# A change to a kernel

A Trainium2 kernel in raw Bass. Each change is traced through the code before it is run; then its result is given, and at the end why.

## The inputs

From the reference program:

~~~python
D_MODEL = 1024
BATCH = 1
SEQ = 512
DEPTH = 1
DEC_BATCH = 8
DEC_SEQ = 4
PAST_LEN = 4096
PAGE_SIZE = 128
CONF_DIM = D_MODEL // 2
CONF_KW = 31
SSM_DINNER = D_MODEL
SSM_HEADDIM = 64
SSM_HEADS = SSM_DINNER // SSM_HEADDIM
SSM_GROUPS = 2
SSM_DSTATE = 128
SSM_KW = 4
SSM_CHUNK = 128
SSM_CONV_DIM = SSM_DINNER + 2 * SSM_GROUPS * SSM_DSTATE
GMLP_DIM = D_MODEL // 2
GMLP_GROUPS = 4
GMLP_CHUNK = 128
D_FF = 2816
FFN_KW = 3
N_BRANCH = 3
EPS = 1e-6
IN_DIM = 2 * CONF_DIM + SSM_DINNER + SSM_CONV_DIM + SSM_HEADS + 2 * GMLP_DIM
kernel_name = "hybrid_conformer_ssd_gmlp_decoder_step"
~~~

The reference program's inputs, by name, type and shape:

~~~text
x_prompt: float32 [1, 512, 1024]
x_sample: float32 [8, 4, 1024]
state_conv_a: float32 [1, 8, 30, 512]
state_ssm: float32 [1, 8, 16, 64, 128]
state_conv_ssm: float32 [1, 8, 3, 1536]
state_conv_ffn: float32 [1, 8, 2, 2816]
norm1_g: float32 [1, 1024]
w_in: float32 [1, 1024, 4624]
w_gate: float32 [1, 1024, 3072]
b_gate: float32 [1, 3072]
conf_conv_w: float32 [1, 31, 512]
conf_conv_b: float32 [1, 512]
conf_ln_g: float32 [1, 512]
conf_ln_b: float32 [1, 512]
conf_w_out: float32 [1, 512, 1024]
ssm_conv_w: float32 [1, 4, 1536]
ssm_conv_b: float32 [1, 1536]
ssm_dt_bias: float32 [1, 16]
ssm_a_log: float32 [1, 16]
ssm_d: float32 [1, 16]
ssm_norm_g: float32 [1, 1024]
ssm_w_out: float32 [1, 1024, 1024]
gmlp_ln_g: float32 [1, 512]
gmlp_ln_b: float32 [1, 512]
gmlp_w_s: float32 [1, 4, 128, 128]
gmlp_b_s: float32 [1, 4, 128]
gmlp_w_out: float32 [1, 512, 1024]
w_o: float32 [1, 1024, 1024]
norm2_g: float32 [1, 1024]
ffn_w_up: float32 [1, 1024, 5632]
ffn_conv_w: float32 [1, 3, 2816]
ffn_conv_b: float32 [1, 2816]
ffn_w_down: float32 [1, 2816, 1024]
final_norm_g: float32 [1024]
~~~

## The kernel

This version passes the check below. Parts that the changes do not touch are left out, as marked.

~~~python
from contextlib import ExitStack
import numpy as np
import concourse.bass as bass
from concourse import mybir
F32 = mybir.dt.float32
F32R = mybir.dt.float32r
ACT = mybir.ActivationFunctionType
ALU = mybir.AluOpType
P = 128
D, SEQ, NB, TS = 1024, 512, 8, 4
SMP = NB * TS
TOK = SEQ + SMP
HALF = TOK // 2
KD = D // P
CONF, CKW = 512, 31
HEADS, HD, STATE, SKW, XBC = 16, 64, 128, 4, 1536
FF, FKW = 2816, 3
NF = FF // P
FFA = 12
FFB = NF - FFA
CH = 128
NCH = SEQ // CH
EPS = 1e-6
SLOTS = 4
WARM = (24, 2, 3, 8)
SAMPLES_AFTER = (0, 0, 0, 1, 1, 2, 2, 2)
H0_BUFS = 4
# ... lines 28 to 34 stand in the diff
ELEM = KD * P
PHASES = [
    ("A", 2, (8, 8, 8, 8), 1),
    ("VU", 2, (8, 8, 8, 8), 1),
    ("X", 3, (8, 8, 8, 8), 1),
    ("G2", 4, (8, 4, 8, 4), 1),
    ("G0", 4, (8, 4, 8, 4), 1),
    ("Z", 2, (8, 8, 8, 8), 1),
    ("G1", 4, (8, 8, 8, 8), 1),
    ("WO", 2, (8, 8, 8, 8), 1),
    ("U1", 6, (8, 8, 8, 8), 1),
    ("D1", 4, (6, 6, 6, 6), 2),
    ("U2", 5, (8, 8, 8, 8), 1),
    ("D2", 4, (5, 5, 5, 5), 2),
]
class Phase:
    def __init__(self, name, quads, kb, per_block, quad0, pair0):
        self.name, self.quads, self.kb, self.per_block = name, quads, kb, per_block
        self.quad0, self.pair0 = quad0, pair0
        self.pairs_per_quad = 2 // per_block
    def pair(self, i, s):
        if self.per_block == 2:
            return i + self.pair0
        return i * 2 + (self.pair0 + s // 2)
    def acc(self, s):
        return s // 2 if self.per_block == 2 else s % 2
def phases():
    out, q, p = {}, 0, 0
    for name, quads, kb, per_block in PHASES:
        out[name] = Phase(name, quads, kb, per_block, q, p)
        q += quads
        p += quads * (2 // per_block)
    return out
PARAM_BLOCKS = [("norm1_g", KD), ("b_gate", 3 * KD), ("conf_w", 4 * CKW), ("conf_b", 4), ("conf_ln_g", 4),
                ("conf_ln_b", 4), ("ssm_w", 12 * SKW), ("ssm_b", 12), ("ssm_g", KD), ("ssm_d", KD),
                ("gmlp_ln_g", 4), ("gmlp_ln_b", 4), ("norm2_g", KD), ("ffn_w", NF * FKW), ("ffn_b", NF),
                ("final_g", KD)]
PARAM_AT, _n = {}, 0
for _name, _k in PARAM_BLOCKS:
    PARAM_AT[_name] = _n
    _n += _k
N_PARAM = _n
def line(k):
    return k - 1 + SEQ + NB * (k - 1 + TS)
def loop(e, lo, hi, body):
    if hi - lo == 1:
        body(lo)
    elif hi > lo:
        with e.Fori(lo, hi) as i:
            body(i)
# ... lines 85 to 94 left out
def build(nc, ins, outs):
    ph = phases()
    order = [x[0] for x in PHASES]
    with ExitStack() as ctx:
        def sb(name, shape, dt=F32):
            return ctx.enter_context(nc.sbuf_tensor(name, shape, dt))
        sems = {}
        def sem(name):
            if name not in sems:
                sems[name] = ctx.enter_context(nc.semaphore(name))
            return sems[name]
# ... lines 106 to 113 left out
        mixed = sb("mixed", [P, KD, TOK])
        ca = sb("ca", [P, 4, TOK])
        temps = sb("temps", [P, 6, 576])
# ... lines 117 to 131 left out
        with ExitStack() as early:
            part0, part1, part2 = (early.enter_context(nc.sbuf_tensor(f"part{n}", [P, 8 * TOK], F32))
                                   for n in range(3))
        branch = sb("branch", [P, 24, TOK], F32R)
# ... lines 136 to 148 left out
        v_sb = mixed[:, 0:4]
        (line_a,) = carve(part1, (P, 4, line(CKW)))
        vnat, ws_t, bs, ws_s = carve(part2, (P, 5, CONF), (P, 4, CH), (P, 4, CH), (SMP, 4, SMP))
        (h_chunk,) = carve(part0, (P, NCH, D))
# ... lines 153 to 158 left out
        z_s = vnat[:, 0].rearrange("p (a n) -> p a n", n=SMP)[:, 0:KD]
# ... lines 160 to 168 left out
        def T(r, n=TOK):
            return temps[:, r, 0:n]
        dt_rows = temps[0:HEADS, 5, 0:TOK]
# ... lines 172 to 174 left out
        misc = ctx.enter_context(nc.psum_tensor("misc", [P, 4, 512], F32))
# ... lines 176 to 225 left out
        def split_hi(act, p, i, s):
            n = p.kb[s] * P
            act.wait_ge(w_landed[s], i * 16 + (p.quad0 + 1) * 16)
            act.activation(w_split[:, s, 0, 0:n], w_raw[:, s, 0:n], ACT.Copy).then_inc(w_hi[s], 1)
# ... lines 230 to 324 left out
        def _(sp):
# ... lines 326 to 331 left out
            for j in range(4):
                sp.dma_start(samples(line_a[:, j], CKW - 1 + SEQ, CKW)[:, :, 0:CKW - 1],
# ... lines 334 to 353 left out
            for j in range(4):
                sp.dma_start(outs["conv_a_p"][:, j], line_a[:, j, SEQ:SEQ + CKW - 1]).then_inc(sem("stored_a"), 16)
                sp.dma_start(outs["conv_a_s"][:, j], samples(line_a[:, j], CKW - 1 + SEQ, CKW)[:, :, TS:])\
# ... lines 357 to 402 left out
        def _(pool):
# ... lines 404 to 415 left out
            def history(hist, f, par, k, conv, taps, done):
                wait(pool, conv, f * taps - taps)
                pool.tensor_copy(samples(temps[:, par], k - 1 + SEQ, k)[:, :, 0:k - 1], pick(hist, f)).then_inc(done, 1)
            def tails(tail, f, par, k, done):
                n = k - 1
                dst = pick(tail, f)
                pool.tensor_copy(dst[:, 0:n], temps[:, par, SEQ:SEQ + n]).then_inc(done, 1)
                pool.tensor_copy(dst[:, n:].rearrange("p (b t) -> p b t", b=NB),
                                 samples(temps[:, par], n + SEQ, k)[:, :, TS:]).then_inc(done, 1)
            pool.memset(eps[:, :], EPS).then_inc(sem("eps_set"), 1)
            pool.memset(temps[0:64, 5, 0:TOK], 0.0).then_inc(sem("rows_zero"), 1)
            pool.memset(line_a[:, :, 0:CKW - 1], 0.0).then_inc(sem("zeros_a"), 1)
# ... lines 428 to 438 left out
            pool.memset(temps[:, 0:2, 0:SKW - 1], 0.0).then_inc(sem("zeros_x"), 1)
            def merge(name, n0):
                p = ph[name]
                def work(i, r):
# ... lines 443 to 447 left out
                    pool.tensor_tensor(pick(mixed, j), pick(mixed, j), T(2), ALU.add).then_inc(sem("merged"), 1)
# ... lines 449 to 469 left out
            pool.memset(temps[:, 0:2, 0:FKW - 1], 0.0).then_inc(sem("zeros_f"), 1)
# ... lines 471 to 486 left out
        def _(act):
            def hi_blocks(name, n, src, dst):
                for j in range(n):
                    act.wait_ge(sem(name + "_f32"), j + 1)
                    act.activation(dst(j), src(j), ACT.Copy).then_inc(sem(name + "_hi"), 1)
# ... lines 492 to 507 left out
            hi_blocks("n1", KD, norm_block, lambda j: h_split[:, j, 0])
            split_hi(act, ph["A"], 0, 2)
            split_hi(act, ph["A"], 0, 3)
            def evac_a(i, s):
                if s % 2 == 0:
                    wait(act, acc_free[1], 2 * i + s // 2 - 1)
                    act.activation(halves(T(s // 2)), acc(0), ACT.Sigmoid).then_inc(acc_free[0], 1)
            act_phase(act, "A", evac_a, unroll=True)
            def evac_vu(i, s):
                a = s % 2
                act.activation(halves((v_sb if i == 0 else u_sb)[:, s]), acc(a), ACT.Gelu_apprx_tanh)\
                    .then_inc(acc_free[a], 1)
            act_phase(act, "VU", evac_vu, unroll=True)
            def to_line(a, r, k):
                for n, (src, dst) in enumerate(zip(acc_pieces(a), line_pieces(temps[:, r], k))):
                    ins_ = act.activation(dst, src, ACT.Copy)
                ins_.then_inc(acc_free[a], 1)
            def silu_x(j):
                cv = temps[:, 2 + j % 2]
                act.wait_ge(sem("x_conv"), (SKW - 1) * (j + 1))
                act.activation(xbc[:, j, 0:SEQ], cv[:, 0:SEQ], ACT.Silu, bias=param("ssm_b", j))
                act.activation(xbc[:, j, SEQ:TOK].rearrange("p (b t) -> p b t", b=NB),
                               conv_pieces(cv, SKW)[2], ACT.Silu, bias=param("ssm_b", j)).then_inc(sem("xbc_done"), 1)
            def evac_x(i, s):
                b = 4 * i + s
                wait(act, sem("x_conv"), (SKW - 1) * (b - 1))
                if b < 2:
                    act.wait_ge(acc_free[1], 4)
                act.activation(tail_x[:, b].rearrange("p (g t) -> p g t", g=NB + 1), acc_tails(s % 2, SKW), ACT.Copy)\
                    .then_inc(sem("tail_x"), 1)
                act.activation(samples(temps[:, s % 2], SKW - 1 + SEQ, SKW)[:, :, 0:SKW - 1], hist_x[:, b], ACT.Copy)
                to_line(s % 2, s % 2, SKW)
                act.wait_ge(acc_free[s % 2], ph["X"].pair(i, s) + 1)
                if b < 2:
                    act.wait_ge(sem("zeros_x"), 1)
                n = line(SKW) - SKW + 1
                act.activation(T(2 + s % 2, n), temps[:, s % 2, 0:n], ACT.Copy, scale=param("ssm_w", b * SKW))\
                    .then_inc(sem("x_first"), 1)
            def beside_x(i, s):
                b = 4 * i + s
                if b >= 1:
                    silu_x(b - 1)
                if b == 1:
                    root("gl", CONF)
                if b == 2:
                    act.wait_ge(sem("dt_sum"), 1)
                    act.activation(dt_rows[:, 0:SEQ], misc[0:HEADS, 2], ACT.Copy)
                    act.activation(dt_rows[:, SEQ:TOK], misc[0:HEADS, 1, 0:SMP], ACT.Copy).then_inc(sem("dt_rows"), 1)
                if b == 5:
                    act.wait_ge(sem("dt_abs"), 1)
# ... lines 558 to 569 stand in the diff
            def gmlp_hi(g):
                act.wait_ge(sem("gm_f32"), g + 1)
                act.activation(branch[:, gmlp_at(g)[0]], u_sb[:, g], ACT.Copy).then_inc(sem("gm_hi"), 1)
            act.wait_ge(sem("hist_landed"), 32)
            act_phase(act, "X", evac_x, unroll=True, between=beside_x)
            silu_x(11)
            def evac_branch(name, g, n0):
                def evac(i, s):
                    j = i * 2 + s // 2
                    if s % 2 == 0:
                        if g == 2:
                            wait(act, acc_free[1], ph["G2"].pair0 + j - 1 if j >= 2 else 0)
                        else:
                            wait(act, sem("merged"), j + (n0 - 1))
                        act.activation(halves(T(s // 2)), acc(0), ACT.Sigmoid,
                                       bias=param("b_gate", i * 2 + (8 * g + s // 2))).then_inc(acc_free[0], 1)
                    elif g != 2:
                        wait(act, sem("merged"), j + n0)
                        act.activation(halves(T(2)), acc(1), ACT.Copy).then_inc(acc_free[1], 1)
                return evac
            def beside_g2(i, s):
                if (i, s) == (0, 2):
                    act.wait_ge(sem("to_end_arg"), 2)
                    act.activation(small[:, TO_END], small[:, TO_END], ACT.Exp).then_inc(sem("dec_exp"), 1)
                    act.activation(small[:, DECAY, 0:NCH * HEADS], small[:, TOTAL, 0:NCH * HEADS], ACT.Exp)\
                        .then_inc(sem("dec_exp"), 1)
                if (i, s) == (0, 2):
                    act.wait_ge(sem("a_turned"), 1)
                    act.activation(a_split[0:HEADS, 0:SEQ], misc[0:HEADS, 2], ACT.Copy)
                    act.activation(a_split[0:HEADS, SEQ:TOK], misc[0:HEADS, 3, 256:256 + SMP], ACT.Copy)\
                        .then_inc(sem("a_hi"), 1)
                if (i, s) == (2, 0):
                    root("cf", CONF)
                if (i, s) in ((2, 2), (2, 3)):
                    for j in (2 * s - 4, 2 * s - 3):
                        act.wait_ge(sem("cf_scaled"), j + 1)
                        act.wait_ge(sem("stored_a"), 16 * 8)
                        act.activation(ca[:, j], ca[:, j], ACT.Silu, bias=param("conf_ln_b", j))\
                            .then_inc(sem("cf_f32"), 1)
                        act.wait_ge(sem("cf_f32"), j + 1)
                        act.activation(branch[:, conf_at(j)[0]], ca[:, j], ACT.Copy).then_inc(sem("cf_hi"), 1)
                if i == 3:
                    act.wait_ge(sem("cf_lo"), 4)
                    act.wait_ge(sem("xb_turned"), s + 1)
                    act.activation(bnat[:, s], misc[:, 2, 0:2 * STATE], ACT.Copy).then_inc(sem("bnat"), 1)
            act.wait_ge(sem("xbc_done"), 12)
            p = ph["G2"]
            ev = evac_branch("G2", 2, 0)
            for i in range(p.quads):
                act_quad(act, p, i, (p, i + 1) if i + 1 < p.quads else after(p), ev, beside_g2)
# ... lines 620 to 636 left out
            def beside_z(i, s):
                if (i, s) == (0, 1):
                    act.wait_ge(sem("xb_turned"), NCH + 1)
                    act.activation(b_stack[0:32], misc[0:SMP, 2, 0:2 * STATE], ACT.Copy)
                    act.activation(b_stack[32:64], misc[0:SMP, 2, 0:2 * STATE], ACT.Copy).then_inc(sem("bnat"), 1)
                if (i, s) == (0, 2):
                    act.wait_ge(sem("s_diff"), 1)
                    act.activation(temps[0:SMP, 4, 0:512], temps[0:SMP, 4, 0:512], ACT.Exp).then_inc(sem("s_exp"), 1)
                    act.activation(T(5, 512), misc[:, 0], ACT.Exp).then_inc(sem("s_exp"), 1)
                    act.wait_ge(sem("xw"), NCH + 1)
                    act.activation(xw_stack[0:32], xw_s, ACT.Copy)
                    act.activation(xw_stack[64:96], xw_s, ACT.Copy).then_inc(sem("xw_hi"), 1)
# ... lines 649 to 656 left out
            def merged_hi(blocks):
                for j in blocks:
                    act.wait_ge(sem("merged"), 9 + j)
                    act.activation(branch[:, mixed_at(j)[0]], mixed[:, j], ACT.Copy).then_inc(sem("mx_hi"), 1)
# ... lines 661 to 667 left out
            def up(name, f0):
                p = ph[name]
                def quad(i, ahead):
                    for r in range(2):
# ... lines 672 to 684 left out
                        act.activation(pick(branch, i * 2 + r), T(4 + r), ACT.Copy).then_inc(sem("f_hi"), 1)
# ... lines 686 to 699 left out
        def _(pe):
            def channel_sum(src, done):
                for half in range(2):
                    mm = pe.matmul(misc[:, half, 0:HALF], ones, src[:, tokens(half)], start=True, stop=True)
                mm.then_inc(done, 1)
            groups = [(h * HALF + o, n) for h in range(2) for o, n in ((0, P), (P, P), (HALF - P, HALF - 2 * P))]
            def token_sum(src):
                for c, (t0, _) in enumerate(groups):
                    mm = pe.matmul(misc[:, 3, c:c + 1], src[:, t0:t0 + P], ones[:, 0:1], start=True, stop=True)
                mm.then_inc(sem("rms_sum"), 1)
            def keep_warm(n):
                for _ in range(n):
                    pe.matmul(misc[:, 2, 0:P], ones, ident, start=True, stop=True)
            def spread_rms(name):
                pe.wait_ge(sem("rms_inverse"), nth(name))
                for c, (t0, n) in enumerate(groups):
                    at = t0 % HALF + P - n
                    mm = pe.matmul(misc[:, c // 3, at:at + n], rms[:, 1, c:c + 1].to_broadcast([P, P]),
                                   ident[:, P - n:P], start=True, stop=True)
                mm.then_inc(sem("rms_spread"), 1)
            def lo_ready(name, slots=(0,)):
                def ready(s, k):
                    if s == slots[0]:
                        pe.wait_ge(sem(name + ("_lo", "_lo_odd")[k % 2]), k // 2 + 1)
                return ready
            def in_order(name, slots):
                def ready(s, k):
                    if s in slots:
                        pe.wait_ge(sem(name), k + 1 + slots[s])
                return ready
            pe.wait_ge(sem("consts_landed"), 16)
            keep_warm(WARM[0])
            pe.wait_ge(sem("n1_added"), KD - 1)
            token_sum(T(2))
            keep_warm(WARM[1])
            spread_rms("n1")
            keep_warm(WARM[2])
            p = ph["A"]
            pe_quad(pe, p, 0, h_rhs, lo_ready("n1"))
            pe_quad(pe, p, 1, h_rhs)
            def turn_dt():
                pe.wait_ge(sem("dt_rows"), 1)
                for c in range(NCH):
                    pe.transpose(misc[:, 2, c * HEADS:(c + 1) * HEADS], dt_rows[:, c * CH:(c + 1) * CH],
                                 ident[0:HEADS, 0:HEADS])
                pe.transpose(misc[0:SMP, 2, NCH * HEADS:(NCH + 1) * HEADS], dt_rows[:, SEQ:TOK],
                             ident[0:HEADS, 0:HEADS]).then_inc(sem("dt_raw"), 1)
            def turn_vn():
                pe.wait_ge(sem("vn_done"), 4)
                for c in range(NCH):
                    if c == 2:
                        pe.wait_ge(sem("dt_read"), 1)
# ... lines 752 to 757 stand in the diff
                mm.then_inc(sem("v_turned"), 1)
            def mix_tokens(pieces):
                pe.wait_ge(sem("vnat"), NCH + 1)
                pe.wait_ge(sem("ws_masked"), 2)
                for g in pieces:
                    b0 = 2 * (g % 2)
                    if g >= 2:
                        pe.wait_ge(sem("mix_read"), g - 1)
                    for c in range(NCH):
                        pe.matmul(misc[:, b0, c * CH:(c + 1) * CH], vnat[:, c, g * P:(g + 1) * P], ws_t[:, g],
                                  start=True, stop=True)
                    pe.matmul(misc[:, b0 + 1, 0:SMP], vnat[0:SMP, NCH, g * P:(g + 1) * P], ws_s[:, g],
                              start=True, stop=True).then_inc(sem("mix"), 1)
            n4 = NCH * HEADS
            def cumulate():
                pe.wait_ge(sem("adt"), 1)
                pe.wait_ge(sem("mix_read"), 4)
                pe.matmul(misc[:, 3, 0:n4], tri, small[:, ADT, 0:n4], start=True, stop=True)
                pe.matmul(misc[0:SMP, 3, n4:n4 + HEADS], mask_s[:, 0], small[0:SMP, ADT, n4:n4 + HEADS],
                          start=True, stop=True)
                pe.matmul(misc[:, 3, 80:80 + n4], ones, small[:, ADT, 0:n4], start=True, stop=True)
                pe.matmul(misc[0:SMP, 3, 80 + n4:160], mask_s[:, 1], small[0:SMP, ADT, n4:n4 + HEADS],
                          start=True, stop=True).then_inc(sem("cum"), 1)
            def turn_rows():
                pe.wait_ge(sem("to_end_arg"), 2)
                for c in range(NCH):
                    pe.transpose(misc[0:HEADS, 2, c * CH:(c + 1) * CH], small[:, A_CUM, c * HEADS:(c + 1) * HEADS],
                                 ident)
                pe.transpose(misc[0:HEADS, 3, 256:256 + SMP], small[0:SMP, A_CUM, n4:n4 + HEADS],
                             ident[0:SMP, 0:SMP]).then_inc(sem("a_turned"), 1)
            def turn_xb(c):
                if c == 0:
                    pe.wait_ge(sem("cf_scaled"), 4)
                    pe.wait_ge(sem("a_rows"), 1)
                elif c < NCH:
                    pe.wait_ge(sem("xdt"), 2 * c)
                    pe.wait_ge(sem("bnat"), c)
                rows, cols = (P, slice(c * CH, (c + 1) * CH)) if c < NCH else (SMP, slice(SEQ, TOK))
                for j in range(KD):
                    pe.transpose(misc[0:rows, j // 4, (j % 4) * P:(j % 4 + 1) * P], xbc[:, j, cols], ident)
                for g in range(2):
                    mm = pe.transpose(misc[0:rows, 2, g * P:(g + 1) * P], xbc[:, 8 + g, cols], ident)
                mm.then_inc(sem("xb_turned"), 1)
            def chunk_sum(c):
                if c == 0:
                    pe.wait_ge(sem("xdt"), 2 * NCH)
                    pe.wait_ge(sem("bnat"), NCH)
                pe.wait_ge(sem("xw"), c + 1)
                for g in range(2):
# ... lines 807 to 819 left out
            def spread(h):
                if h == 0:
                    pe.wait_ge(sem("cbm"), 2)
                if h >= 2:
                    pe.wait_ge(sem("a_exp"), h - 1)
                pe.matmul(misc[:, h % 2], head_of[0:48, h:h + 1].to_broadcast([48, P]), a_split[0:48, 0:SEQ],
                          start=True, stop=True).then_inc(sem("a_spread"), 1)
            def y_head(h):
                b0, rows = 2 + (h // 2) % 2, slice((h % 2) * HD, (h % 2 + 1) * HD)
                if h == 0:
                    pe.wait_ge(sem("chunk_state"), 2 * NCH)
                if h % 2 == 0 and h >= 4:
                    pe.wait_ge(sem("y_sum"), h // 2 - 1)
                pe.wait_ge(sem("mix_head"), h + 1)
                pe.wait_ge(sem("c_decayed"), h + 1)
                for c in range(NCH):
                    cols = slice(c * CH, (c + 1) * CH)
                    mm = pe.matmul(misc[rows, b0, cols], xdt[:, c, h * HD:(h + 1) * HD], T(4 + h % 2, SEQ)[:, cols],
                                   start=True, stop=(c == 0))
                    if c:
                        mm = pe.matmul(misc[rows, b0, cols], h_chunk[:, c - 1, h * HD:(h + 1) * HD],
                                       c_dec[:, h % 2, cols], start=False, stop=True)
                mm.then_inc(sem("y_head"), 1)
            def project_dt():
                pe.wait_ge(sem("dt_w"), 1)
                for k in range(KD):
                    for n, (wp, xp) in enumerate(((0, 0), (0, 1), (1, 0))):
                        for bank, cols in ((2, slice(0, SEQ)), (1, slice(SEQ, TOK))):
                            mm = pe.matmul(misc[0:HEADS, bank, 0:cols.stop - cols.start], w_dt_split[:, wp, k],
                                           h_split[:, k, xp, cols],
                                           start=(k == 0 and n == 0), stop=(k == KD - 1 and n == 2))
                mm.then_inc(sem("dt_sum"), 1)
            def beside_u(s):
                if s == 1:
                    pe.wait_ge(sem("gl_sum"), 1)
                    channel_sum(T(4), sem("gl_mean"))
            pe_quad(pe, ph["VU"], 0, h_rhs)
            pe_quad(pe, ph["VU"], 1, h_rhs, between=beside_u)
            def beside_x(i):
                def between(s):
                    if (i, s) == (0, 0):
                        pe.wait_ge(sem("gl_sq"), 1)
                        token_sum(T(4))
                    if (i, s) == (0, 1):
                        project_dt()
                    if (i, s) == (0, 3):
                        pe.wait_ge(sem("dt_rows"), 1)
                        spread_rms("gl")
                    if (i, s) == (1, 0):
# ... lines 869 to 874 stand in the diff
                        cumulate()
                return between
            for i in range(ph["X"].quads):
                pe_quad(pe, ph["X"], i, h_rhs, between=beside_x(i))
            def beside_g2(i):
                def between(s):
                    if (i, s) == (0, 1):
                        turn_rows()
                    if (i, s) == (1, 2):
                        pe.wait_ge(sem("cf_sum"), 1)
                        channel_sum(T(4), sem("cf_mean"))
                    if (i, s) == (2, 0):
                        pe.wait_ge(sem("a_rows"), 1)
                        pe.wait_ge(sem("cf_sq"), 1)
                        token_sum(T(4))
                    if (i, s) == (2, 1):
                        spread_rms("cf")
                    if i == 3:
                        turn_xb(s)
                return between
            p = ph["G2"]
            rhs = merge_rhs(gmlp_at)
            for i in range(p.quads):
                pe_quad(pe, p, i, rhs, in_order("gm_lo", {1: 0}) if i == 0 else None, beside_g2(i))
            heads = head_groups()
            def beside_g0(i):
                def between(s):
                    if i == 0:
                        chunk_sum(s)
                    if (i, s) == (1, 0):
                        cb_products()
                    k = 4 * i + s
                    for h in heads[k - 1] if k else ():
                        y_head(h)
                    for h in heads[k]:
                        spread(h)
                return between
            p = ph["G0"]
            rhs = merge_rhs(conf_at)
            for i in range(p.quads):
                pe_quad(pe, p, i, rhs, in_order("cf_lo", {1: 0}) if i == 0 else None, beside_g0(i))
            def turn_samples():
                pe.wait_ge(sem("a_exp"), HEADS)
                pe.wait_ge(sem("y_sum"), 8)
                turn_xb(NCH)
                for g in range(2):
                    mm = pe.matmul(misc[0:SMP, 3, g * SMP:(g + 1) * SMP], xbc[:, 8 + g, SEQ:TOK],
                                   xbc[:, 10 + g, SEQ:TOK], start=True, stop=True)
                mm.then_inc(sem("cb"), 1)
# ... lines 924 to 929 left out
            def y_new_tokens():
                pe.wait_ge(sem("s_mix"), 1)
                pe.wait_ge(sem("b_masked"), 1)
                for h in range(HEADS):
                    rows = slice((h % 2) * HD, (h % 2 + 1) * HD)
                    mm = pe.matmul(misc[rows, 2, 256 + (h // 2) * SMP:256 + (h // 2 + 1) * SMP], xdt_s[:, h * HD:(h + 1) * HD],
                                   temps[0:SMP, 4, h * SMP:(h + 1) * SMP], start=True, stop=True)
# ... lines 937 to 999 left out
        def _(dve):
# ... lines 1001 to 1003 left out
                ins_.then_inc(sem("dve_chain"), 1)
                dve.wait_ge(sem("dve_chain"), chained[0])
# ... lines 1006 to 1018 left out
                dve.reciprocal(rms[:, 1], rms[:, 0]).then_inc(sem("rms_inverse"), 1)
            def rstd(name):
                inverse(name)
                dve.wait_ge(sem("rms_spread"), nth(name))
            dve.wait_ge(sem("rows_zero"), 1)
            link(dve.tensor_copy(a_split[:, :], temps[0:64, 5, 0:TOK]))
            for j in range(1, KD):
                dve.wait_ge(sem("n1_sq"), j + 1)
                if j >= 2:
                    dve.wait_ge(sem("n1_added"), j - 1)
                dve.tensor_tensor(T(2), T(0) if j == 1 else T(2), T(j % 2), ALU.add).then_inc(sem("n1_added"), 1)
            rstd("n1")
            dve.wait_ge(sem("params_landed"), 16)
            def scaled(name):
                return lambda j: dve.scalar_tensor_tensor(out=halves(norm_block(j)), in0=halves(xbc[:, j]),
                                                          scalar=param(name, j), in1=stat, op0=ALU.mult, op1=ALU.mult)
            operand("n1", KD, scaled("norm1_g"), norm_block, h_parts)
            dve.wait_ge(sem("small_landed"), 16 * 6)
            dve.tensor_copy(head_of[:, :], heads_f32[:, :])
            link(dve.tensor_copy(w_dt_split[:, 0], w_dt[:, :, :]))
            dve.tensor_tensor(w_dt_split[:, 1], w_dt[:, :, :], w_dt_split[:, 0].bitcast(F32), ALU.subtract)\
                .then_inc(sem("dt_w"), 1)
            def lo(name, i, s):
                split_lo(dve, ph[name], i, s)
            order_next = {"A": ("VU", 0), "VU": ("X", 0), "X": ("G2", 0)}
            def lo_ahead(name, i, s):
                if i + 1 < ph[name].quads:
                    lo(name, i + 1, s)
                else:
                    lo(*order_next[name], s)
            next_tap = [0, 0, 0, 0]
            tap_at = [0, 0, 0, 0]
            last = [None]
            ready = [0]
            def conf_taps(n):
                for _ in range(n):
                    open_ = [b for b in range(ready[0]) if next_tap[b] < CKW]
                    if not open_:
                        return
                    b = min(open_, key=lambda b: (b == last[0], b // 2, next_tap[b]))
                    t, last[0] = next_tap[b], b
                    next_tap[b] += 1
                    w = param("conf_w", b * CKW + t)
                    src, dst = line_a[:, b, t:t + SEQ], ca[:, b, 0:SEQ]
                    if t == 0:
                        ins_ = dve.tensor_scalar(dst, src, w, param("conf_b", b), ALU.mult, ALU.add)
                    else:
                        dve.wait_ge(sem("dve_chain"), tap_at[b])
                        ins_ = dve.scalar_tensor_tensor(out=dst, in0=src, scalar=w, in1=dst,
                                                        op0=ALU.mult, op1=ALU.add)
# ... lines 1069 to 1075 stand in the diff
                w = params[:, PARAM_AT["conf_w"] + b * CKW:PARAM_AT["conf_w"] + (b + 1) * CKW]
                for t in range(TS):
                    ins_ = dve.tensor_tensor(products[:, :, t], ln[:, :, t:t + CKW],
                                             w.unsqueeze(1).to_broadcast([P, NB, CKW]), ALU.mult)
                link(ins_)
                new = ca[:, b, SEQ:TOK]
                link(dve.tensor_reduce(new.rearrange("p (b t) -> p b t", b=NB), products, mybir.AxisListType.X,
                                       ALU.add))
                chained[0] += 1
                dve.tensor_scalar(new, new, param("conf_b", b), None, ALU.add).then_inc(sem("dve_chain"), 1)
            dve.wait_ge(sem("zeros_a"), 1)
            dve.wait_ge(sem("hist_a_landed"), 64)
            for b in range(4):
                lo_ahead("A", b // 2, 2 * (b % 2))
                conf_taps(TAPS_A[0])
                dve.wait_ge(acc_full[1], b + 1)
                dve.wait_ge(acc_free[0], b + 1)
                for src, sig, dst in zip(acc_pieces(1), [T(b % 2)[:, 0:HALF], T(b % 2)[:, HALF:SEQ],
                                                         T(b % 2)[:, SEQ:].rearrange("p (b t) -> p b t", b=NB)],
                                         line_pieces(line_a[:, b], CKW)):
                    ins_ = dve.tensor_tensor(dst, src, sig, ALU.mult)
                ins_.then_inc(acc_free[1], 1)
                dve.wait_ge(acc_free[1], b + 1)
                ready[0] = b + 1
                lo_ahead("A", b // 2, 2 * (b % 2) + 1)
                conf_taps(TAPS_A[1])
            for s in range(SLOTS):
                lo_ahead("VU", 0, s)
                conf_taps(TAPS_V)
            def mask_mixes():
                dve.wait_ge(sem("gmlp_landed"), 16 * GMLP_LOADS)
                dve.tensor_tensor(ws_t, ws_t, tri.unsqueeze(1).to_broadcast([P, 4, CH]), ALU.mult)\
                    .then_inc(sem("ws_masked"), 1)
                dve.tensor_tensor(ws_s, ws_s, mask_s[:, 0].unsqueeze(1).to_broadcast([SMP, 4, SMP]), ALU.mult)\
                    .then_inc(sem("ws_masked"), 1)
            def x_conv(f):
                par, n = f % 2, line(SKW) - SKW + 1
                dve.wait_ge(sem("x_first"), f + 1)
                cv = T(2 + par, n)
                for t in range(1, SKW):
                    src, w = temps[:, par, t:t + n], param("ssm_w", f * SKW + t)
                    if t > 1:
                        conf_taps(1)
                        dve.wait_ge(sem("x_conv"), f * (SKW - 1) + t - 1)
                    dve.scalar_tensor_tensor(out=cv, in0=src, scalar=w, in1=cv, op0=ALU.mult, op1=ALU.add)\
                        .then_inc(sem("x_conv"), 1)
                lo_ahead("X", f // 4, f % 4)
            def four_sum(src, done):
                link(dve.tensor_tensor(T(4), src[:, 0], src[:, 1], ALU.add))
# ... lines 1125 to 1151 left out
                dve.memset(small[:, X_DT], 0.0).then_inc(sem("dve_chain"), 1)
                dve.wait_ge(sem("dve_chain"), chained[0])
# ... lines 1154 to 1180 left out
                                         op0=ALU.mult, op1=ALU.mult).then_inc(sem("adt"), 1)
            def gmlp_lo(g):
                dve.wait_ge(sem("gm_hi"), g + 1)
                dve.tensor_tensor(branch[:, gmlp_at(g)[1]], u_sb[:, g], branch[:, gmlp_at(g)[0]].bitcast(F32),
                                  ALU.subtract).then_inc(sem("gm_lo"), 1)
            def gmlp_mixed(g):
                b0 = 2 * (g % 2)
                dve.wait_ge(sem("mix"), g + 1)
                wait(dve, sem("gm_f32"), g)
                dve.tensor_tensor(T(4, SEQ).rearrange("p (c t) -> p c t", c=NCH),
                                  misc[:, b0].rearrange("p (c t) -> p c t", c=NCH),
                                  bs[:, g].unsqueeze(1).to_broadcast([P, NCH, CH]), ALU.add)
                dve.tensor_tensor(temps[:, 4, SEQ:TOK].rearrange("p (b t) -> p b t", b=NB),
                                  misc[:, b0 + 1, 0:SMP].rearrange("p (b t) -> p b t", b=NB),
                                  bs[:, g, 0:TS].unsqueeze(1).to_broadcast([P, NB, TS]), ALU.add)\
                    .then_inc(sem("mix_read"), 1)
                dve.wait_ge(sem("mix_read"), g + 1)
                dve.tensor_tensor(u_sb[:, g], u_sb[:, g], T(4), ALU.mult).then_inc(sem("gm_f32"), 1)
            def read_sums():
                dve.wait_ge(sem("cum"), 1)
                dve.tensor_copy(small[:, A_CUM, 0:n4], misc[:, 3, 0:n4])
                dve.tensor_copy(small[0:SMP, A_CUM, n4:], misc[0:SMP, 3, n4:n4 + HEADS])
                dve.tensor_copy(small[:, TOTAL, 0:n4], misc[:, 3, 80:80 + n4])
                link(dve.tensor_copy(small[0:SMP, TOTAL, n4:], misc[0:SMP, 3, 80 + n4:160]))
                chained[0] += 1
                dve.memset(small[:, TO_END, n4:], 0.0).then_inc(sem("dve_chain"), 1)
                dve.tensor_tensor(small[:, TO_END, 0:n4], small[:, TOTAL, 0:n4], small[:, A_CUM, 0:n4], ALU.subtract)\
                    .then_inc(sem("to_end_arg"), 1)
                dve.wait_ge(sem("dve_chain"), chained[0])
                dve.tensor_tensor(small[0:SMP, TO_END, n4:], small[0:SMP, TOTAL, n4:], small[0:SMP, A_CUM, n4:],
                                  ALU.subtract).then_inc(sem("to_end_arg"), 1)
            def split_rows():
                dve.wait_ge(sem("a_hi"), 1)
                dve.tensor_tensor(a_split[32:48, 0:SEQ], misc[0:HEADS, 2], a_split[0:HEADS, 0:SEQ].bitcast(F32),
                                  ALU.subtract)
                dve.tensor_tensor(a_split[32:48, SEQ:TOK], misc[0:HEADS, 3, 256:256 + SMP],
                                  a_split[0:HEADS, SEQ:TOK].bitcast(F32),
                                  ALU.subtract).then_inc(sem("a_rows"), 1)
            for s in range(SLOTS):
                lo_ahead("VU", 1, s)
                conf_taps(TAPS_U[s])
                if s == 0:
                    dve.wait_ge(acc_free[0], 6)
                    dve.wait_ge(acc_free[1], 6)
                    four_sum(v_sb, sem("gl_sum"))
                if s == 2:
                    center(v_sb, "gl")
            for f in range(12):
                x_conv(f)
# ... lines 1230 to 1238 stand in the diff
                    scale(v_sb, "gl", "gmlp_ln_g", sem("vn_scaled"))
                    dve.wait_ge(sem("vn_scaled"), 4)
                    for j in range(4):
                        dve.tensor_scalar(v_sb[:, j], v_sb[:, j], param("gmlp_ln_b", j), None, ALU.add)\
                            .then_inc(sem("vn_done"), 1)
# ... lines 1244 to 1256 stand in the diff
            def merge_first(j):
                p = ph["G2"]
                dve.wait_ge(acc_free[0], p.pair0 + j + 1)
                dve.wait_ge(acc_full[1], p.pair0 + j + 1)
                if j == 0:
                    dve.wait_ge(sem("v_turned"), NCH + 1)
                    dve.wait_ge(sem("stored_v"), 16)
                dve.tensor_tensor(halves(mixed[:, j]), acc(1), halves(T(j % 2)), ALU.mult).then_inc(acc_free[1], 1)
            def g2_slot(i, s):
                if s % 2:
                    merge_first(2 * i + s // 2)
                if i + 1 < ph["G2"].quads:
                    lo("G2", i + 1, s)
            read_sums()
            for i in range(2):
                for s in range(SLOTS):
                    g2_slot(i, s)
                    if (i, s) == (0, 3):
                        split_rows()
                    if (i, s) == (1, 1):
                        conf_taps(4 * CKW)
                        dve.wait_ge(sem("dve_chain"), chained[0])
                        four_sum(ca, sem("cf_sum"))
                    elif (i, s) == (1, 3):
                        center(ca, "cf")
                    else:
                        conf_taps(TAPS_G2)
            g2_slot(2, 0)
            inverse("cf")
            g2_slot(2, 1)
            scale(ca, "cf", "conf_ln_g", sem("cf_scaled"))
            g2_slot(2, 2)
            dve.wait_ge(sem("stored_a"), 16 * 8)
            def conf_lo(j):
                dve.wait_ge(sem("cf_hi"), j + 1)
                dve.tensor_tensor(branch[:, conf_at(j)[1]], ca[:, j], branch[:, conf_at(j)[0]].bitcast(F32),
                                  ALU.subtract).then_inc(sem("cf_lo"), 1)
            conf_lo(0)
            conf_lo(1)
            g2_slot(2, 3)
            conf_lo(2)
            conf_lo(3)
            def x_times_dt(c):
                rows = P if c < NCH else SMP
                dve.wait_ge(sem("xb_turned"), c + 1)
                for r in range(2):
                    dst = (xdt[:, c] if c < NCH else xdt_s)[:, r * 512:(r + 1) * 512]
                    dve.tensor_tensor(dst.rearrange("p (h d) -> p h d", h=8),
                                      misc[0:rows, r].rearrange("p (h d) -> p h d", h=8),
# ... lines 1306 to 1375 left out
            def y_times_z(b):
# ... lines 1377 to 1379 left out
                dve.tensor_copy(z_s[:, b], temps[:, b % 2, SEQ:TOK]).then_inc(sem("yz"), 1)
# ... lines 1381 to 1388 left out
            def sample_decays():
                mixs = temps[0:SMP, 4, 0:512]
# ... lines 1391 to 1440 left out
            for r in range(2):
                rows = slice(r * HD, (r + 1) * HD)
                ins_ = dve.tensor_tensor(ys[rows].rearrange("p (j i) -> p j i", j=KD),
                                         misc[rows, 2, 0:KD * SMP].rearrange("p (j i) -> p j i", j=KD),
                                         temps[rows, 5, 0:512].rearrange("p (j r i) -> p j r i", j=KD, r=2)[:, :, r],
# ... lines 1446 to 1456 left out
            for n in (4, 2, 1):
                dst = ys[:, 0:n * SMP] if n > 1 else temps[:, 2, SEQ:TOK]
# ... lines 1459 to 1474 left out
            for j in range(KD):
                dve.wait_ge(sem("mx_hi"), j + 1)
                dve.tensor_tensor(branch[:, mixed_at(j)[1]], mixed[:, j], branch[:, mixed_at(j)[0]].bitcast(F32),
# ... lines 1478 to 1489 left out
            def up(name, f0):
                p = ph[name]
                def quad(i):
                    for r in range(2):
# ... lines 1494 to 1498 left out
                        for t in range(FKW):
                            src, w = temps[:, r, t:t + n_out], param("ffn_w", i * (2 * FKW) + ((f0 + r) * FKW + t))
# ... lines 1501 to 1509 left out
                        for src, sil, dst in zip(acc_pieces(1), conv_pieces(temps[:, 2 + r], FKW),
# ... lines 1511 to 1544 left out
def kernel(**inputs):
# ... lines 1546 to 1598 left out
    shapes = {
        "y": (P, KD, TOK), "conv_a_p": (P, 4, CKW - 1), "conv_a_s": (P, 4, NB, CKW - 1),
# ... lines 1601 to 1625 left out
~~~

## The check

Each version is built for the chip and then run in the instruction-level simulator with its race detector on. The run must end, and the outputs must be finite and agree with the reference within bounds. A version can fail by a data race, a semaphore race, a deadlock, NaN or inf, wrong values, a read of memory that it has not written, or a refusal by the build. The simulator fills memory that was never written with NaN and refuses most reads of bytes that still belong to an earlier tile.

## Change 1, to the kernel above

~~~diff
--- before.py
+++ after.py
@@ -28,7 +28,7 @@
 TAPS_A = (7, 7)
 TAPS_V = 6
 TAPS_U = (3, 7, 0, 2)
-TAPS_X = (4, 4, 4, 4, 2, 3, 2, 4, 4, 2, 2, 4)
+TAPS_X = (5, 4, 5, 2, 3, 1, 3, 3, 2, 2, 1, 1)
 TAPS_G2 = 3
 GMLP_LOADS = 2 + NB
 HEADS_AFTER = (0, 0, 0, 0, 0, 1, 1, 2, 1, 2, 1, 2, 2, 1, 2, 1)
@@ -558,12 +558,12 @@
                     act.activation(small[:, EXPN], small[:, ABS], ACT.Exp, scale=-1.0).then_inc(sem("dt_exp"), 1)
                     act.activation(bias_rows[:, 1], bias_rows[:, 1], ACT.Exp).then_inc(sem("dt_exp"), 1)
                 if b == 6:
-                    for c in range(NCH + 1):
+                    for c in range(NCH):
                         act.wait_ge(sem("v_turned"), c + 1)
-                        if c < NCH:
-                            act.activation(vnat[:, c], misc[:, c], ACT.Copy).then_inc(sem("vnat"), 1)
-                        else:
-                            act.activation(vnat[0:SMP, c], misc[0:SMP, 0], ACT.Copy).then_inc(sem("vnat"), 1)
+                        act.activation(vnat[:, c], misc[:, c], ACT.Copy).then_inc(sem("vnat"), 1)
+                if b == 7:
+                    act.wait_ge(sem("v_turned"), NCH + 1)
+                    act.activation(vnat[0:SMP, NCH], misc[0:SMP, 0], ACT.Copy).then_inc(sem("vnat"), 1)
                 if b >= 10:
                     gmlp_hi(2 * (b - 10))
                     gmlp_hi(2 * (b - 10) + 1)
@@ -752,6 +752,7 @@
                     for j in range(4):
                         mm = pe.transpose(misc[:, c, j * P:(j + 1) * P], v_sb[:, j, c * CH:(c + 1) * CH], ident)
                     mm.then_inc(sem("v_turned"), 1)
+            def turn_vn_samples():
                 pe.wait_ge(sem("vnat"), 1)
                 for j in range(4):
                     mm = pe.transpose(misc[0:SMP, 0, j * P:(j + 1) * P], v_sb[:, j, SEQ:TOK], ident)
@@ -869,6 +870,8 @@
                         turn_dt()
                     if (i, s) == (1, 2):
                         turn_vn()
+                    if (i, s) == (1, 3):
+                        turn_vn_samples()
                     if i == 2 and s < 2:
                         mix_tokens((0, 1) if s == 0 else (2, 3))
                     if (i, s) == (2, 3):
@@ -1069,7 +1072,7 @@
                     chained[0] += 1
                     tap_at[b] = chained[0]
                     ins_.then_inc(sem("dve_chain"), 1)
-            products = temps[:, 4:6].rearrange("p r n -> p (r n)")[:, 0:SMP * CKW]\
+            products = part0[:, 0:SMP * CKW]\
                 .rearrange("p (b t k) -> p b t k", b=NB, t=TS)
             def conf_samples(b):
                 ln = samples(line_a[:, b], CKW - 1 + SEQ, CKW)
@@ -1230,9 +1233,8 @@
                 conf_taps(TAPS_X[f])
                 if f == 2:
                     inverse("gl")
-                if f in (7, 8):
-                    conf_samples(2 * f - 14)
-                    conf_samples(2 * f - 13)
+                if f in (5, 9, 10, 11):
+                    conf_samples(max(f - 8, 0))
                 if f == 3:
                     mask_mixes()
                 if f == 4:
@@ -1244,13 +1246,14 @@
                     dt_read()
                 if f == 6:
                     softplus()
-                if f == 9:
+                if f == 8:
                     gmlp_mixed(0)
                     gmlp_mixed(1)
+                if f == 9:
+                    gmlp_mixed(2)
+                    gmlp_mixed(3)
                 if f == 10:
-                    gmlp_mixed(2)
                     gmlp_lo(0)
-                    gmlp_mixed(3)
                     gmlp_lo(1)
             gmlp_lo(2)
             gmlp_lo(3)
~~~

### Trace

1. The hunks in order.
- `TAPS_X`: per-`f` counts of conformer taps on VectorE. Touches `line_a`, `ca`, `dve_chain`.
- ScalarE `beside_x`: the fifth `vnat` copy (misc bank 0 to `vnat[0:SMP, NCH]`) moves from b == 6 to b == 7.
- TensorE: the sample transposes become `turn_vn_samples`.
- TensorE `beside_x`: that function is called at (1, 3).
- `products`: moves from `temps[:, 4:6]` to `part0[:, 0:SMP * CKW]`, 32*31 = 992 fp32 per partition.
- `conf_samples`: from f = 7, 8 (two each) to f = 5, 9, 10, 11 (one each).
- `gmlp_mixed(0..3)`: from f = 9, 9, 10, 10 to f = 8, 8, 9, 9. `gmlp_lo(0)` and `gmlp_lo(1)` stay at f = 10.

2. Taps. Does the smaller sum leave taps undone? The new tuple sums to 5+4+5+2+3+1+3+3+2+2+1+1 = 32, the old one to 39. Four lines need 4*31 = 124. Phase A gives 49 (the first call has `ready[0]` = 0), V gives 24, U gives 12, and the inner `conf_taps(1)` gives 2*12 = 24. With 32 that exceeds 124, and `conf_taps(4 * CKW)` at (1, 1) of G2 drains any rest. `tap_at[b]` comes from the running `chained[0]`, so each tap still waits for its predecessor. This closes.

3. The split transposes. Does bank 0 collide? `turn_vn_samples` opens with `pe.wait_ge(sem("vnat"), 1)`, so ScalarE has read bank 0 before PE writes it. ScalarE then waits `v_turned` >= NCH + 1 = 5 before its bank 0 read. `mix_tokens` at (2, 0) waits `vnat` >= 5, so PE does not rewrite bank 0 earlier. The b = 6 copies read banks 0 to 3, each after its own `v_turned` count. After the transposes `v_sb` is first overwritten in `merge_first`, behind `v_turned` >= 5. This closes.

4. Does the b == 7 wait form a cycle? PE at (1, 3) needs `vnat` 1, given at b = 6 on ScalarE. ScalarE at b = 7 needs `v_turned` 5, given at (1, 3). The quad 2 low weights come from `lo_ahead("X", f // 4, f % 4)` at f = 4..7, behind `x_conv` of those blocks. None of those is gated by the fifth `vnat` copy. The printed lines show no cycle; the bodies of `pe_quad` and `act_phase` are left out.

5. `gmlp_mixed(2)` and `(3)` at f = 9 wait for `mix` 3 and 4. `mix_tokens((2, 3))` runs at (2, 1), with waits `mix_read` >= 1 and >= 2. Those are incremented by `gmlp_mixed(0)` and `(1)` at f = 8, which need `mix` 1 and 2 from (2, 0). PE slot b = 9 needs nothing from VectorE at f = 9 or later in the printed lines. T(4) is rewritten in `gmlp_mixed(g)` behind `wait(dve, sem("gm_f32"), g)`. `conf_samples` no longer uses `temps[:, 4:6]`, so it does not disturb that row. `cumulate` waits `mix_read` >= 4, met earlier than before. No hang follows.

6. Who owns the bytes of `part0`? The three `part` tensors are entered in `early`, which is closed before `branch = sb("branch", [P, 24, TOK], F32R)`. 3 * 8 * TOK = 24 * TOK with TOK = 544, so `branch` takes the same bytes: blocks 0..7 over `part0`, 8..15 over `part1`, 16..23 over `part2`. `products` spans 992 floats: all of block 0 (544) and 448 floats of block 1.

7. Which `branch` blocks does the gMLP operand use? `gmlp_at` is left out, so its place has to come from the printed ordering. At b = 10 ScalarE does `gmlp_hi(0)` behind `gm_f32` >= 1 only.
- `part1`: `line_a` takes 4 * line(31) floats. line(31) = 30 + 512 + 8*34 = 814, total 3256, which reaches into block 13. It is live until the taps and the `stored_a` DMAs end, and conf operands wait on `stored_a`, so they lie there.
- `part2`: `vnat`, `ws_t`, `bs`, `ws_s` take 2560 + 512 + 512 + 128 = 3712 floats, reaching into block 22. In the passing code `gmlp_hi(0)` has no order against `mix` 3 and 4, which read `vnat` and `ws_t`.
- `part0`: only `h_chunk` is carved in the printed lines, and it is used by `y_head` in G0, after G2.
So eight hi/lo blocks for four groups fit naturally in blocks 0..7. Only blocks 14, 15 and 23 are also free, so at least some must be in `part0`; keeping both blocks 0 and 1 unused would take a scattered mapping.

8. Is `products` ordered against those operand writes? The old scratch in `temps[:, 4:6]` was disjoint from `branch`. The new sequence on VectorE:
- f = 5: `conf_samples(0)`, long before any `gm_f32`. It is harmless: `gmlp_mixed(0)` is later on VectorE and `gmlp_hi(0)` waits for its increment.
- f = 8: `gmlp_mixed(0)` and `(1)` raise `gm_f32` to 2.
- f = 9: `x_conv(9)` brings `x_conv` to 30, then `conf_samples(1)` writes and reduces `products`, then `gmlp_mixed(2)` and `(3)`.
- f = 10: `conf_samples(2)`, then `gmlp_lo(0)`, `gmlp_lo(1)`.
- f = 11: `conf_samples(3)`.
ScalarE at b = 10 issues `silu_x(9)` (needs `x_conv` >= 30) and then `gmlp_hi(0)` and `gmlp_hi(1)`, needing `gm_f32` >= 1 and 2. All three are met before `conf_samples(1)` starts. `evac_x` at b = 10 needs only `x_conv` >= 27. No wait in between sees the reduce of `conf_samples(1)`, which increments only `dve_chain`. The write of the high part and the writes and reads of `products` are therefore unordered. `conf_samples(2)` has no wait on `gm_hi` either.

9. Could later ordering save the values? `conf_samples(3)` at f = 11 follows `gmlp_lo(0)`, which waited `gm_hi` >= 1. It therefore writes 992 floats of products over finished operand blocks. PE reads those in G2 through `merge_rhs(gmlp_at)`, guarded only by `gm_lo`. `gmlp_lo(2)` and `(3)` come after it and repair nothing of groups 0 and 1. Wrong values would follow too, after the race at f = 9 and 10.

10. The remaining edges of `conf_samples`. The multiply's `link` waits before the reduce, and the reduce's `link` waits before the bias add, so reuse of `products` between calls is ordered. `ca[:, b, SEQ:TOK]` is read by `four_sum` behind `dve_chain`. Both SBUF inputs of each multiply start at partition 0. A plain fp32 view of `part0` is a legal VectorE output. No fault here.

11. Weighing. The transposes, bank 0, taps and the earlier `gmlp_mixed` close. The riskiest access is `products` in `part0`, whose bytes are `branch` blocks 0 and 1. With the gMLP operand there, ScalarE's `gmlp_hi` at b = 10 and VectorE's `conf_samples` at f = 9 and 10 touch the same SBUF bytes with no wait between, and this is met before the corrupted operand reaches an output. The doubt is the unprinted `gmlp_at`; a mapping that avoids blocks 0 and 1 could let the version pass. The forecast is a data race.

Verdict before the run: it fails with a data race (chance of passing: 17 in 100).

### Result

The version failed with a data race.

~~~text
RaceCondition: Single-core race (core 0)
WRITE(branch) without proper synchronization with prior op READ(part0) which is DVE instruction #279, but this WRITE is only synchronized with DVE instructions through #273.
Prior Instruction I-8563 : DVE TensorReduce wait:S[dve_chain]>=155 out=[dt.float32@ca_set+1056:[[2176, 128], [1, 32]]] in=[dt.float32@part0_set:[[4352, 128], [31, 32], [1, 31]]] op=AluOpType.add axis=AxisListType.X  update:S[dve_chain]++1
Current Instruction I-1418 : ACT Activation wait:S[gm_f32]>=1 out=[dt.float32r@branch_set:[[13056, 128], [1, 544]]] in=[dt.float32@u_sb_set:[[2176, 128], [1, 544]], 0, 1, 0] func=ActivationFunctionType.Copy  update:S[gm_hi]++1
~~~

## Trying a fix

Steps 6 to 8 found it: the current write is `gmlp_hi(0)` into block 0 of `branch`, ordered only through DVE #273; the unprotected prior read is `TensorReduce` #279, the one over `products` in `part0`. Scratch is needed outside the gMLP operand; the 1096 floats of `part1` behind `line_a` hold its 992.

~~~diff
--- before.py
+++ after.py
@@ -1073,5 +1073,5 @@
                     tap_at[b] = chained[0]
                     ins_.then_inc(sem("dve_chain"), 1)
-            products = part0[:, 0:SMP * CKW]\
+            products = part1[:, 4 * line(CKW):4 * line(CKW) + SMP * CKW]\
                 .rearrange("p (b t k) -> p b t k", b=NB, t=TS)
             def conf_samples(b):
~~~

The scratch becomes floats 3256 to 4247 of `part1`, within its 4352 and clear of `line_a`. In `branch` these are the last 8 floats of block 13, all of block 14 and 440 of block 15. If the conf operand lies there, its writes wait for `cf_scaled`, after every `conf_samples`. The risk is a left-out mapping that puts gMLP blocks or another early view in that tail; the message places only group 0's high part, so passing is likely but not certain. Chance of passing: 83 in 100.

The patched version passed the check.

The run confirms that moving the scratch cures the race; the patched version was not run on a chip. The order of change 1 stays, and it gives up only `part0` as the scratch's place. `carve` is left out, so that `line_a` fills the first 3256 floats of `part1`, and that the tail is free, was likely, not shown. A wait before `gmlp_hi(0)` alone would leave `conf_samples(3)` writing over operand bytes.

## Why change 1 failed

The rule, from the overview page of the Trainium skill, is that engines run in parallel and synchronize only through semaphores. Before the change the scratch lay in `temps[:, 4:6]`, disjoint from `branch`, so `gmlp_hi` needed no order against `conf_samples`. A chip would be harmed: the activation may overwrite products still being read, and `conf_samples(3)` could spoil the finished operand (not run).

The trace in hindsight. The forecast was right. Steps 6 and 8 decided it, and both hold. Step 7 inferred the place of `gmlp_at` from live bytes, since its lines are left out; offset 0 in the message settles it for group 0's high part. Its statement that `gmlp_hi(0)` has no order against `mix` 3 and 4 is not shown either: TensorE's program order could carry such an order through an accumulator wait, and `act_phase` and `pe_quad` are left out. The tap count of step 2 recounts to 49 + 24 + 12 + 24 + 32 = 141, above 124. Step 9's second fault was not run, and it is gone from the patched version with the scratch. That version's pass also closes the doubt of step 4 about a cycle over the unprinted `pe_quad` and `act_phase`.

To carry over. When scratch moves into a tensor whose scope closed before another allocation, map its bytes onto the later tensor and check every engine's accesses there against the scratch's reads and writes, in both directions: the scratch must not be written over operand bytes still needed. A wait that counts only increments raised before a scratch read does not by itself place a later write after that read.
